# A change to a kernel

A Trainium2 kernel in Tile for eight cores. Each change is traced through the code before it is run; then its result is given, and at the end why.

## The inputs

From the reference program:

~~~python
D_MODEL = 1024
BATCH = 1
SEQ = 256
DEPTH = 1
ATTN_HEADS = 8
HEAD_DIM = 64
ATTN_WIDTH = ATTN_HEADS * HEAD_DIM
CONV_GROUPS = 8
CONV_CH = D_MODEL - ATTN_WIDTH
MIX_WIDTH = ATTN_WIDTH + CONV_CH
IN_COLS = 3 * ATTN_WIDTH + 2 * CONV_CH
CONV_KERNEL = 31
MOBA_BLOCK = 256
MOBA_TOPK = 3
Q_CHUNK = 128
NUM_BUCKETS = 32
MAX_DISTANCE = 128
D_FF = -(-8 * D_MODEL // (3 * 256)) * 256
RMS_EPS = 1e-6
LN_EPS = 1e-5
NEG_INF = -1e30
ATTN_SCALE = HEAD_DIM ** -0.5
kernel_name = 'hymba_moba_conformer_block'
_drawn_inputs = setup_float32
def setup_float32(seed: int = 0) -> dict:
    key = jax.random.key(0)
    ks = jax.random.split(key, 16)
    f32 = jnp.float32
    nrm = lambda k, shape, scale: jax.random.normal(k, shape, f32) * scale
    return {
        'x': jax.random.normal(ks[0], (BATCH, SEQ, D_MODEL), f32),
        'mix_norm_g': 1.0 + nrm(ks[1], (DEPTH, D_MODEL), 0.02),
        'w_in': nrm(ks[2], (DEPTH, D_MODEL, IN_COLS), D_MODEL ** -0.5),
        'rel_bias': nrm(ks[3], (NUM_BUCKETS, ATTN_HEADS), 0.5),
        'conv_w': nrm(ks[4], (DEPTH, CONV_KERNEL, CONV_CH), CONV_KERNEL ** -0.5),
        'conv_b': nrm(ks[5], (DEPTH, CONV_CH), 0.02),
        'conv_ln_g': 1.0 + nrm(ks[6], (DEPTH, CONV_CH), 0.02),
        'conv_ln_b': nrm(ks[7], (DEPTH, CONV_CH), 0.02),
        'w_out': nrm(ks[8], (DEPTH, MIX_WIDTH, D_MODEL), MIX_WIDTH ** -0.5),
        'ffn_norm_g': 1.0 + nrm(ks[9], (DEPTH, D_MODEL), 0.02),
        'w_gate': nrm(ks[10], (DEPTH, D_MODEL, D_FF), D_MODEL ** -0.5),
        'w_up': nrm(ks[11], (DEPTH, D_MODEL, D_FF), D_MODEL ** -0.5),
        'w_down': nrm(ks[12], (DEPTH, D_FF, D_MODEL), D_FF ** -0.5),
        'final_norm_g': 1.0 + nrm(ks[13], (D_MODEL,), 0.02),
    }
def setup_float32(seed=0):
    import zlib
    import numpy as np
    out = dict(_drawn_inputs(seed))
    spreads = {}
    factors = {'mix_norm_g': 4.926,
     'conv_b': 9.284,
     'conv_ln_g': 16.941,
     'conv_ln_b': 17.611,
     'ffn_norm_g': 4.177,
     'final_norm_g': 7.515}
    for name, (base, spread) in spreads.items():
        noise = np.random.default_rng([zlib.crc32(name.encode()), seed]).standard_normal(out[name].shape)
        drawn = base * np.exp(spread * noise) if base else spread * noise
        out[name] = __import__('jax').numpy.asarray(drawn.astype(out[name].dtype))
    for name, factor in factors.items():
        out[name] = (out[name] * factor).astype(out[name].dtype)
    return out
def setup_inputs():
    return {k: jnp.asarray(v).astype(jnp.bfloat16) for k, v in setup_float32(0).items()}
~~~

## The kernel

This version passes the check below. Lines that stand in the diff are not repeated here, as marked.

~~~python
import contextlib
import math
import ml_dtypes
import numpy as np
import concourse.bass as bass
from concourse import mybir
from concourse.kernels.custom_comms.operand import DstId, remote_transfer
from concourse.libnrt import PhysicalAddress, get_dma_mask_from_physical, logical_to_physical_core_id
BF = mybir.dt.bfloat16
F32 = mybir.dt.float32
ACT = mybir.ActivationFunctionType
OP = mybir.AluOpType
AX = mybir.AxisListType
AXES = ("core_a", "core_b", "hbm")
ALL = [list(range(8))]
NEG = -1e30
def input_shard_spec():
    return {
        "rel_bias": (None, AXES),
        "conv_w": (None, None, AXES),
        "conv_b": (None, AXES),
        "conv_ln_g": (None, AXES),
        "conv_ln_b": (None, AXES),
        "w_out": (None, None, AXES),
        "ffn_norm_g": (None, AXES),
        "w_gate": (None, None, AXES),
        "w_up": (None, None, AXES),
        "w_down": (None, AXES, None),
    }
def _bucket(d):
    if d < 16:
        return d
    v = 16 + int(np.float32(np.log(np.float32(d) / np.float32(16))) / np.float32(math.log(8.0)) * np.float32(16))
# ... lines 34 to 55 stand in the diff
            tc.add_manual_dep(inst.ins, e.ins.name,
                              mybir.DependencyInfo(mybir.DependencyClass.Sync, mybir.DependencyReason.DATA),
                              reason="load pacing")
    with tc.sbuf_pool(name="sb", bufs=1) as sb, tc.psum_pool(name="pp", bufs=7) as pp, \
            tc.psum_pool(name="pd", bufs=1) as pdm, \
            nc.allow_non_contiguous_dma(reason="small vectors and head slices"):
        def T(name, shape, dt=F32):
            return sb.tile(shape, dt, name=name)
# ... lines 64 to 87 stand in the diff
            nc.sync.dma_start(out=xt[:, 1], in_=ins["x"][0, 128:256, :])
# ... lines 89 to 157 stand in the diff
                    i2[:].unsqueeze(1).to_broadcast([128, hi - lo, 64]),
                    wt[:, lo:hi].unsqueeze(2).to_broadcast([128, hi - lo, 64]),
                    OP.mult,
                )
            def xpose(i, lo, n):
                ps = P("ps_xT", BF)
                for k in range(n):
                    nc.tensor.transpose(ps[:, 128 * k:128 * k + 128], xt[:, i, 128 * (lo + k):128 * (lo + k) + 128], ident)
                return ps
            def evict(i, lo, n, ps):
                nc.vector.tensor_tensor(
                    xT[:, lo:lo + n, 128 * i:128 * i + 128],
                    ps[:, 0:128 * n].rearrange("p (k t) -> p k t", k=n),
                    g1[:, lo:lo + n].unsqueeze(2).to_broadcast([128, n, 128]),
                    OP.mult,
# ... lines 173 to 230 stand in the diff
            def gather(name, src, **pat):
                cc.remote_dma_broadcast_einops(coll_tiles[name][:], src, remote_sem=sem[name], **pat)
            def to_rank0(name, src):
                for arm in tc.SwitchCoreId([mybir.EngineType.Pool], n=256):
                    rank = arm.logical % 8
                    dst = logical_to_physical_core_id(arm.logical - rank, arm.node_id_4 & 1, trn_type="TRN2")
                    pa = PhysicalAddress.from_phys(dst)
                    mask = get_dma_mask_from_physical(arm.pa.phys, dst)
                    free = [e for e in range(16) if mask >> e & 1]
                    per = len(free) // 8
                    cc.remote_dma_fused([
                        remote_transfer(
                            dst_ids=[DstId(rid=pa.rid, pnc=pa.pnc)],
                            dma_engine_mask=sum(1 << e for e in free[per * j:per * j + per]),
                            remote_sem=sem[name].sem,
                            src=src[16 * j:16 * j + 16, :],
                            dst=coll_tiles[name][16 * rank:16 * rank + 16, 128 * j:128 * j + 128],
                        ) for j in range(8)])
                    if rank == 0:
                        total = 0
                        for q in range(8):
                            sp = logical_to_physical_core_id(arm.logical + q, arm.node_id_4 & 1, trn_type="TRN2")
                            total += bin(get_dma_mask_from_physical(sp, dst)).count("1") // 8 * 8
                        cc.wait_inc(sem[name], total, acquire=[coll_tiles[name][:]])
# ... lines 255 to 368 stand in the diff
                                     start=True, stop=True)
                nc.scalar.copy(pT[i][:, 0:128 * (i + 1)], ps[:, 0:128 * (i + 1)])
            def collect(i):
                ps = P("ps_o")
# ... lines 373 to 489 stand in the diff
                    pd_in = T("pd_in%d%d" % (i, c), [128, 512], BF)
                    for e in range(2):
                        lo = 512 * c + 256 * e
                        ps = P("ps_d")
                        for m in range(3):
                            nc.tensor.matmul(ps[:, 0:256], lhsT=aT[0:kk[m], m, tok], rhs=wd[0:kk[m], m, lo:lo + 256],
                                             start=(m == 0), stop=(m == 2))
                        if e == 0:
                            nc.vector.tensor_scalar(pd_in[:, 0:256], ps[:, 0:256], r2[:, i:i + 1], None, OP.mult)
                        else:
                            nc.scalar.activation(pd_in[:, 256:512], ps[:, 0:256], ACT.Copy, scale=r2[:, i:i + 1])
                    gather("pd%d%d" % (i, c), pd_in[:], rearrange="R (S p) f -> S (R p) f")
            def final(i):
                hr = arrive("hr%d" % i)
                ps = P("ps_f")
                nc.tensor.matmul(ps[:, 0:128], lhsT=hr[:].rearrange("f s p -> f (s p)"), rhs=ident, start=True, stop=False)
                for c in range(2):
                    pd = arrive("pd%d%d" % (i, c))
                    for j in range(4):
# ... lines 509 to 539 stand in the diff
            for i in range(2):
                nc.sync.dma_start(out=out[0, 128 * i:128 * i + 128, :], in_=coll_tiles["o%d" % i][:])
~~~

## The check

Each version is built for the chip and then run in the instruction-level simulator with its race detector on. The run must end, and the outputs must be finite and agree with the reference within bounds. A version can fail by a data race, a semaphore race, a deadlock, NaN or inf, wrong values, a read of memory that it has not written, or a refusal by the build. The simulator fills memory that was never written with NaN and refuses most reads of bytes that still belong to an earlier tile. Tile gives a tile its slot at its first write; tiles of one tag take their slots in the order in which the code first writes them, while other ready work may be reordered; a deadlock over slots is found when the kernel is built. The race detector takes semaphore waits and drains, with what follows from them, as order. Queue order serves between TensorE's matmuls and transposes, except in the row-tile case below; on another engine it does not order a compute instruction's write after an earlier compute instruction's read, whatever the distance. It also counts as data races, when nothing orders them, two engines on one PSUM bank and 32-partition quadrant, reads included; two matmuls from different row tiles of one tiling mode into one bank and quadrant; and two Pool instructions in which different Q7 cores both read or both write the same 16 partitions, the cores being counted from each operand's start partition. A wait on an engine's compute instruction covers its earlier compute instructions. Most reads of SBUF or PSUM bytes last written under another tensor's name are refused, padding included.

## Change 1, to the kernel above

~~~diff
--- before.py
+++ after.py
@@ -34,22 +34,20 @@
     return min(v, 31)
 def _consts():
     p = np.arange(128)
-    a = np.zeros((128, 16), np.float32)
-    a[p, p % 16] = 1.0
-    b = np.zeros((128, 128), np.float32)
-    b[p, 127 - p] = 1.0
-    oh = np.zeros((32, 384), np.float32)
+    a = np.zeros((128, 144), np.float32)
+    a[p, 127 - p] = 1.0
+    a[p, 128 + p % 16] = 1.0
+    oh = np.zeros((32, 256), np.float32)
     for j in range(256):
         oh[_bucket(255 - j), j] = 1.0
-    return [t.astype(ml_dtypes.bfloat16) for t in (a, b, oh)]
+    return [t.astype(ml_dtypes.bfloat16) for t in (a, oh)]
 def kernel(tc, ins, outs):
     nc = tc.nc
     out = outs[0]
     pid = nc.sync.partition_id()
     pid_act = nc.scalar.partition_id()
-    ca_np, cb_np, oh_np = _consts()
+    ca_np, oh_np = _consts()
     ca_d = nc.inline_tensor(ca_np, name="const_a")
-    cb_d = nc.inline_tensor(cb_np, name="const_b")
     oh_d = nc.inline_tensor(oh_np, name="const_oh")
     def after(inst, *events):
         for e in events:
@@ -64,24 +62,18 @@
         def P(name, dt=F32):
             return pp.tile([128, 512 if dt == F32 else 1024], dt, name=name, tag="ps")
         coll_tiles = {}
-        coll_tiles["st"] = T("st_all", [128, 8, 12])
         for i in range(2):
+            coll_tiles["st%d" % i] = T("st_all%d" % i, [128, 8, 6])
             coll_tiles["mx%d" % i] = T("mx_all%d" % i, [128, 8, 128], BF)
             coll_tiles["hg%d" % i] = T("hg_all%d" % i, [128, 8, 128], BF)
+            coll_tiles["ss%d" % i] = T("ss_all%d" % i, [128, 8, 1])
             coll_tiles["hr%d" % i] = T("hr_all%d" % i, [128, 8, 16], BF)
-            coll_tiles["ss%d" % i] = T("ss_all%d" % i, [128, 8, 1])
             for c in range(2):
                 coll_tiles["pd%d%d" % (i, c)] = T("pd_all%d%d" % (i, c), [128, 512], BF)
             coll_tiles["o%d" % i] = T("o_all%d" % i, [128, 1024], BF)
         names = list(coll_tiles)
         with tc.manual_schedule(), contextlib.ExitStack() as stack:
             nc.scalar.preload_act_table(ACT.Exp)
-            dmy = T("dmy", [128, 512], BF)
-            nc.vector.memset(dmy[:], 0.0)
-            dps = pdm.tile([128, 512], F32, name="dps")
-            def warm(n, cols=512):
-                for _ in range(n):
-                    nc.tensor.matmul(dps[:, 0:cols], lhsT=dmy[:, 0:128], rhs=dmy[:, 0:cols], start=True, stop=True)
             xt = T("xt", [128, 2, 1024], BF)
             for h in range(2):
                 nc.sync.dma_start(out=xt[:, 0, 512 * h:512 * h + 512], in_=ins["x"][0, 0:128, 512 * h:512 * h + 512])
@@ -89,69 +81,74 @@
             g1row = T("g1row", [8, 128], BF)
             nc.gpsimd.dma_start(out=g1row[:], in_=ins["mix_norm_g"][0].rearrange("(k p) -> k p", p=128))
             wtmp = T("wtmp", [32, 64], BF)
+            nc.gpsimd.dma_start(out=wtmp[0:31], in_=ins["conv_w"][0])
             w_ag = T("w_ag", [128, 2, 8, 64], BF)
             w_qk = T("w_qk", [128, 8, 2, 64], BF)
             w_v = T("w_v", [128, 8, 64], BF)
             wv5 = ins["w_in"][0].rearrange("(k p) (g h c) -> p k g h c", p=128, g=5, h=8)
             def wslice(g, pid=pid):
                 return wv5[:, :, g, bass.ds(pid, 1), :].rearrange("p k h c -> p k (h c)")
-            ident_f = T("ident_f", [128, 128])
-            nc.gpsimd.memset(ident_f[:], 0.0)
-            nc.gpsimd.affine_select(out=ident_f[:], in_=ident_f[:], compare_op=OP.not_equal, fill=1.0,
+            identp = T("identp", [128, 384], BF)
+            nc.vector.memset(identp[:], 0.0)
+            dmy = T("dmy", [128, 512], BF)
+            nc.vector.memset(dmy[:], 0.0)
+            dps = pdm.tile([128, 512], F32, name="dps")
+            def warm(n, cols=512):
+                for _ in range(n):
+                    nc.tensor.matmul(dps[:, 0:cols], lhsT=dmy[:, 0:128], rhs=dmy[:, 0:cols], start=True, stop=True)
+            ident = identp[:, 128:256]
+            nc.gpsimd.affine_select(out=ident, in_=ident, compare_op=OP.not_equal, fill=1.0,
                                     base=0, pattern=[[-1, 128]], channel_multiplier=1)
-            nc.gpsimd.dma_start(out=wtmp[0:31], in_=ins["conv_w"][0])
-            anti = T("anti", [32, 2, 32], BF)
+            anti = T("anti", [32, 32], BF)
             nc.gpsimd.memset(anti[:], 0.0)
-            for a in range(2):
-                nc.gpsimd.affine_select(out=anti[:, a], in_=anti[:, a], compare_op=OP.not_equal, fill=1.0,
-                                        base=-30 - a, pattern=[[1, 32]], channel_multiplier=1)
-            mhalf = T("mhalf", [128, 4])
+            nc.gpsimd.affine_select(out=anti[:], in_=anti[:], compare_op=OP.not_equal, fill=1.0,
+                                    base=-30, pattern=[[1, 32]], channel_multiplier=1)
+            mhalf = T("mhalf", [128, 1])
             nc.gpsimd.memset(mhalf[:], -0.5)
-            nc.gpsimd.memset(coll_tiles["o1"][:], 0.0)
             vrow = T("vrow", [1, 320], BF)
             nc.scalar.dma_start(out=w_ag[:, 1], in_=wslice(4, pid_act))
             nc.scalar.dma_start(out=w_ag[:, 0], in_=wslice(3, pid_act))
+            nc.scalar.dma_start(out=w_qk[:, :, 0], in_=wslice(0, pid_act))
             rel = T("rel", [32, 1], BF)
             nc.sync.dma_start(out=rel[:], in_=ins["rel_bias"][:, :])
-            oh = T("oh", [32, 384], BF)
+            oh = T("oh", [32, 256], BF)
             nc.sync.dma_start(out=oh[:], in_=oh_d[:, :])
             nc.sync.dma_start(out=vrow[:, 0:64], in_=ins["conv_b"][0:1, :])
-            nc.sync.dma_start(out=w_qk[:, :, 0], in_=wslice(0))
             nc.sync.dma_start(out=w_qk[:, :, 1], in_=wslice(1))
+            nc.sync.dma_start(out=w_v[:], in_=wslice(2))
             nc.sync.dma_start(out=vrow[:, 64:128], in_=ins["conv_ln_g"][0:1, :])
             nc.sync.dma_start(out=vrow[:, 128:192], in_=ins["conv_ln_b"][0:1, :])
-            nc.sync.dma_start(out=w_v[:], in_=wslice(2))
-            cb = T("cb", [128, 128], BF)
-            nc.sync.dma_start(out=cb[:], in_=cb_d[:, :])
-            nc.sync.dma_start(out=vrow[:, 192:320], in_=ins["ffn_norm_g"][0:1, :])
-            ident_t = T("ident", [128, 128], BF)
-            ident = ident_t[:]
-            nc.vector.tensor_copy(ident, ident_f[:])
-            i2 = T("i2", [128, 64], BF)
-            for a in range(2):
-                nc.vector.tensor_copy(i2[64 * a:64 * a + 64, :], ident_f[64 * a:64 * a + 64, 64 * a:64 * a + 64])
-            U = T("U", [128, 144], BF)
-            nc.vector.memset(U[:, 0:16], 0.0)
-            eps = T("eps", [128, 1])
-            nc.vector.memset(eps[:], 1e-6)
-            ones_f = T("ones_f", [128, 1])
-            nc.vector.memset(ones_f[:], 1.0)
+            cst = T("cst", [128, 144], BF)
+            nc.sync.dma_start(out=cst[:], in_=ca_d[:, :])
+            cb, e16 = cst[:, 0:128], cst[:, 128:144]
+            for i in range(2):
+                nc.vector.memset(coll_tiles["o%d" % i][:], 0.0)
+            U = T("U", [128, 288], BF)
+            nc.vector.memset(U[:, 0:32], 0.0)
+            ones_c = T("ones_c", [128, 1], BF)
+            nc.vector.memset(ones_c[:], 1.0)
             ones_r = T("ones_r", [1, 128], BF)
             nc.vector.memset(ones_r[:], 1.0)
             half_r = T("half_r", [1, 128], BF)
             nc.vector.memset(half_r[:], 0.5)
+            eps = T("eps", [128, 1])
+            nc.vector.memset(eps[:], 1e-6)
             erow = T("erow", [1, 384], BF)
-            nc.vector.memset(erow[:], NEG)
-            nc.vector.memset(coll_tiles["o0"][:], 0.0)
-            warm(5)
+            nc.vector.memset(erow[:, 256:384], NEG)
+            i2 = T("i2", [128, 64], BF)
+            for a in range(2):
+                nc.vector.tensor_copy(i2[64 * a:64 * a + 64, :], ident[64 * a:64 * a + 64, 64 * a:64 * a + 64])
+            ident_h = T("ident_h", [128, 128], BF)
+            nc.vector.tensor_scalar(ident_h[:], ident, 0.5, None, OP.mult)
+            warm(4)
             g1 = T("g1", [128, 8])
             ssx = T("ssx", [128, 2])
             junk = T("junk", [128, 1024], BF)
             xT = T("xT", [128, 8, 256], BF)
             r = T("r", [128, 2])
             re = T("re", [128, 2])
-            wdiag = T("wdiag", [128, 32, 64], BF)
-            wt = T("wt", [128, 32], BF)
+            wdiag = T("wdiag", [128, 16, 64], BF)
+            wt = T("wt", [128, 16], BF)
             def diag(eng, lo, hi):
                 eng.tensor_tensor(
                     wdiag[:, lo:hi, :],
@@ -173,58 +170,28 @@
                 )
             def rstd1(i):
                 nc.gpsimd.tensor_scalar(re[:, i:i + 1], ssx[:, i:i + 1], 4e-6, None, OP.add)
-                nc.gpsimd.tensor_tensor(r[:, i:i + 1], re[:, i:i + 1], mhalf[:, 0:1], OP.pow)
+                nc.gpsimd.tensor_tensor(r[:, i:i + 1], re[:, i:i + 1], mhalf[:], OP.pow)
             for i in range(2):
                 nc.scalar.activation(junk[:], xt[:, i], ACT.Square, scale=1.0 / 16, accum_out=ssx[:, i:i + 1])
+            x0a = xpose(0, 0, 4)
             ps = P("ps_g1", BF)
             nc.tensor.transpose(ps[:, 0:8], g1row[:], ident[0:8, 0:8])
             nc.vector.tensor_copy(g1[:], ps[:, 0:8])
-            x0a = xpose(0, 0, 4)
+            x0b = xpose(0, 4, 4)
+            evict(0, 0, 4, x0a)
+            evict(0, 4, 4, x0b)
             ps_w = P("ps_wt")
             for a in range(2):
-                nc.tensor.matmul(ps_w[64 * a:64 * a + 64, 0:32], lhsT=wtmp[0:31, :], rhs=anti[0:31, a],
-                                 start=True, stop=True)
-            x0b = xpose(0, 4, 4)
-            evict(0, 0, 4, x0a)
-            nc.vector.tensor_copy(wt[:], ps_w[:, 0:32])
+                nc.tensor.matmul(ps_w[64 * a:64 * a + 64, 0:16], lhsT=wtmp[0:31, :],
+                                 rhs=anti[0:31].rearrange("j (s h) -> j h s", h=2)[:, a], start=True, stop=True)
+            nc.vector.tensor_copy(wt[:], ps_w[:, 0:16])
             rstd1(0)
-            diag(nc.gpsimd, 4, 7)
-            evict(0, 4, 4, x0b)
+            diag(nc.gpsimd, 0, 8)
+            rstd1(1)
+            diag(nc.gpsimd, 8, 16)
             x1a = xpose(1, 0, 4)
-            x1c = xpose(1, 6, 2)
-            x1b = xpose(1, 4, 2)
-            for k in range(2):
-                nc.scalar.activation(xT[:, 6 + k, 128:256], x1c[:, 128 * k:128 * k + 128], ACT.Copy, scale=g1[:, 6 + k:7 + k])
+            x1b = xpose(1, 4, 4)
             evict(1, 0, 4, x1a)
-            evict(1, 4, 2, x1b)
-            rstd1(1)
-            diag(nc.vector, 0, 4)
-            diag(nc.gpsimd, 7, 20)
-            diag(nc.gpsimd, 20, 32)
-            ps_rel = P("ps_rel")
-            nc.tensor.matmul(ps_rel[0:1, 0:384], lhsT=rel[:], rhs=oh[:], start=True, stop=True)
-            nc.scalar.copy(erow[:, 0:256], ps_rel[0:1, 0:256])
-            bias = T("bias", [128, 256], BF)
-            esrc = erow[:]
-            esrc = bass.AP(esrc.tensor, esrc.offset, [list(esrc.ap[0]), [1, 128], [1, 256]])
-            nc.sync.dma_start(out=bias[:], in_=esrc)
-            wo = T("wo", [128, 8, 128], BF)
-            for b in range(2):
-                nc.sync.dma_start(out=wo[64 * b:64 * b + 64], in_=ins["w_out"][0, 512 * b:512 * b + 512, :].rearrange(
-                    "(r p) n -> p r n", p=64))
-            xres = T("xres", [128, 2, 128], BF)
-            nc.sync.dma_start(out=xres[:], in_=ins["x"][0].rearrange("(i p) (s n) -> p i s n", p=128, s=8)[
-                :, :, bass.ds(pid, 1), :].rearrange("p i s n -> p i (s n)"))
-            e16_t = T("e16", [128, 16], BF)
-            nc.sync.dma_start(out=e16_t[:], in_=ca_d[:, :])
-            e16 = e16_t[:]
-            wg = T("wg", [128, 8, 352], BF)
-            wu = T("wu", [128, 8, 352], BF)
-            def load_gu(t, n, q):
-                return nc.sync.dma_start(out=t[:, 2 * q:2 * q + 2],
-                                         in_=ins[n][0, 256 * q:256 * q + 256, :].rearrange("(r p) n -> p r n", p=128))
-            gu = [(wg, "w_gate", q) for q in range(4)] + [(wu, "w_up", q) for q in range(4)]
-            load_gu(*gu[0])
             cc = stack.enter_context(tc.collective(
                 replica_groups=ALL, shared_outs=[t[:] for t in coll_tiles.values()], sems=len(names)))
             sem = dict(zip(names, cc.sems))
@@ -255,114 +222,88 @@
             def arrive(name):
                 cc.wait_inc(sem[name], 16, acquire=[coll_tiles[name][:]])
                 return coll_tiles[name]
-            pu_ps = P("ps_uT")
-            pgs, pas = [], []
-            for i in range(2):
-                for g, lst in ((1, pgs), (0, pas)):
+            def glu_mm(i):
+                lst = []
+                for g in (1, 0):
                     ps = P("ps_glu")
                     for k in range(8):
                         nc.tensor.matmul(ps[:, 0:64], lhsT=xT[:, k, 128 * i:128 * i + 128], rhs=w_ag[:, g, k],
                                          start=(k == 0), stop=(k == 7))
                     lst.append(ps)
+                return lst
             uu = []
-            for i in range(2):
+            def glu_act(i, pg, pa):
                 th = T("th%d" % i, [128, 64])
-                nc.scalar.activation(th[:], pgs[i][:, 0:64], ACT.Tanh, scale=r[:, i:i + 1])
+                nc.scalar.activation(th[:], pg[:, 0:64], ACT.Tanh, scale=r[:, i:i + 1])
                 ar = T("ar%d" % i, [128, 64])
-                nc.vector.tensor_scalar(ar[:], pas[i][:, 0:64], r[:, i:i + 1], None, OP.mult)
+                nc.vector.tensor_scalar(ar[:], pa[:, 0:64], r[:, i:i + 1], None, OP.mult)
                 u = T("u%d" % i, [128, 64], BF)
                 nc.vector.scalar_tensor_tensor(u[:], th[:], 1.0, ar[:], OP.add, OP.mult)
                 uu.append(u)
-            ps_R = P("ps_R")
-            for i in range(2):
-                nc.tensor.matmul(ps_R[:, 128 * i:128 * i + 128], lhsT=r[:, i:i + 1].to_broadcast([128, 128]),
-                                 rhs=ident_f[:], start=True, stop=True)
-            R = T("R", [128, 256])
-            nc.scalar.copy(R[:], ps_R[:, 0:256])
-            ps_qk = P("ps_qk")
-            def proj_qk(lo, hi):
-                for k in range(lo, hi):
-                    nc.tensor.matmul(ps_qk[:, 0:256], lhsT=w_qk[:, k].rearrange("p a b -> p (a b)"),
-                                     rhs=xT[:, k, :], start=(k == 0), stop=(k == 7))
-            proj_qk(0, 4)
-            for i in range(2):
-                for par in range(2):
-                    nc.tensor.matmul(pu_ps[64 * par:64 * par + 64, 64 * i:64 * i + 64], lhsT=uu[i][:],
-                                     rhs=ident.rearrange("p (m h) -> p h m", h=2)[:, par], start=True, stop=True)
-            nc.vector.tensor_copy(U[:, 16:144], pu_ps[:, 0:128])
-            proj_qk(4, 8)
-            ps_y = P("ps_y")
-            nc.tensor.matmul(ps_y[:, 0:128], lhsT=ones_r[:], rhs=vrow[:, 0:64].unsqueeze(1).to_broadcast([1, 2, 64]),
-                             start=True, stop=False)
-            for s in range(16):
-                nc.tensor.matmul(ps_y[:, 0:128], lhsT=U[:, 16 - s:144 - s],
-                                 rhs=wdiag[:, 2 * s:2 * s + 2, :].rearrange("p a b -> p (a b)"),
-                                 start=False, stop=(s == 15))
+            def u_transpose(i):
+                ps = P("ps_uT")
+                nc.tensor.matmul(ps[0:64, 0:128], lhsT=uu[i][:], rhs=ident, start=True, stop=True)
+                nc.tensor.matmul(ps[64:128, 0:128], lhsT=uu[i][:], rhs=identp[:, 127:255], start=True, stop=(i == 0))
+                if i == 1:
+                    nc.tensor.matmul(ps[64:128, 0:128], lhsT=uu[0][:], rhs=identp[:, 255:383], start=False, stop=True)
+                nc.vector.tensor_copy(U[:, 32 + 128 * i:160 + 128 * i], ps[:, 0:128])
+            ps_y, ygh, st_ev = [], [], []
+            def conv(i):
+                ps = P("ps_y")
+                nc.tensor.matmul(ps[:, 0:64], lhsT=ones_r[:], rhs=vrow[:, 0:64], start=True, stop=False)
+                for s in range(16):
+                    lo = 32 + 128 * i - 2 * s
+                    nc.tensor.matmul(ps[:, 0:64], lhsT=U[:, lo:lo + 128], rhs=wdiag[:, s], start=False, stop=(s == 15))
+                ps_y.append(ps)
+                st_in = T("st_in%d" % i, [128, 6])
+                st_ev.append(nc.vector.bn_stats(st_in[:], ps[:, 0:64]))
+                gather("st%d" % i, st_in[:], repeat="R p f -> S p R f")
+            qk = [T("qk%d" % i, [128, 128], BF) for i in range(2)]
+            v = T("v", [128, 2, 64], BF)
             qT = T("qT", [64, 256], BF)
             kT = T("kT", [64, 256], BF)
-            nc.vector.tensor_tensor(kT[:], ps_qk[64:128, 0:256], R[64:128, :], OP.mult)
-            nc.vector.scalar_tensor_tensor(qT[:], ps_qk[0:64, 0:256], 0.5, R[0:64, :], OP.mult, OP.mult)
-            st_in = T("st_in", [128, 12])
-            for h in range(2):
-                st_ev = nc.vector.bn_stats(st_in[:, 6 * h:6 * h + 6], ps_y[:, 64 * h:64 * h + 64])
-            gather("st", st_in[:], repeat="R p f -> S p R f")
-            pr = [T("pr%d" % i, [128, 256], BF) for i in range(2)]
-            sm = [T("sm%d" % i, [128, 2]) for i in range(2)]
-            dg = [T("dg%d" % i, [128, 128], BF) for i in range(2)]
-            nmax = [T("nmax%d" % i, [128, 1]) for i in range(2)]
-            ps_v3 = P("ps_v3")
-            for q in range(2):
-                nc.tensor.matmul(ps_v3[:, 128 * q:128 * q + 128], lhsT=half_r[:],
-                                 rhs=vrow[:, 64 + 64 * q:128 + 64 * q].unsqueeze(1).to_broadcast([1, 2, 64]),
-                                 start=True, stop=True)
-            v3 = T("v3", [128, 256])
-            nc.scalar.copy(v3[:], ps_v3[:, 0:256])
-            gh, bh = v3[:, 0:128], v3[:, 128:256]
-            scores = []
-            for i in range(2):
-                nk = 128 * (i + 1)
-                ps = P("ps_s")
-                nc.tensor.matmul(ps[:, 0:nk], lhsT=qT[:, 128 * i:128 * i + 128], rhs=kT[:, 0:nk],
-                                 start=True, stop=False)
-                nc.tensor.matmul(ps[:, 0:nk], lhsT=cb[:], rhs=bias[:, 256 - nk:256], start=False, stop=True)
-                scores.append(ps)
-            ygh = T("ygh", [128, 128])
-            nc.vector.tensor_tensor(ygh[:], ps_y[:, 0:128], gh, OP.mult)
-            def soften(i):
-                nk = 128 * (i + 1)
-                nc.vector.tensor_reduce(nmax[i][:], scores[i][:, 0:nk], AX.X, OP.max, negate=True)
-                nc.scalar.activation(pr[i][:, 0:nk], scores[i][:, 0:nk], ACT.Exp, bias=nmax[i][:],
-                                     accum_out=sm[i][:, 0:1])
-            soften(0)
-            ps_g2 = P("ps_g2")
-            nc.tensor.matmul(ps_g2[:, 0:1], lhsT=vrow[:, 192:320], rhs=ones_r[:, 0:1], start=True, stop=True)
-            v = T("v", [128, 2, 64], BF)
-            for i in range(2):
+            def qk_proj(i):
+                ps = P("ps_qk")
+                for k in range(8):
+                    nc.tensor.matmul(ps[:, 0:128], lhsT=xT[:, k, 128 * i:128 * i + 128],
+                                     rhs=w_qk[:, k].rearrange("p a b -> p (a b)"), start=(k == 0), stop=(k == 7))
+                nc.scalar.activation(qk[i][:], ps[:, 0:128], ACT.Copy, scale=r[:, i:i + 1])
+            def v_proj(i):
                 ps = P("ps_v")
                 for k in range(8):
                     nc.tensor.matmul(ps[:, 0:64], lhsT=xT[:, k, 128 * i:128 * i + 128], rhs=w_v[:, k],
                                      start=(k == 0), stop=(k == 7))
                 nc.scalar.activation(v[:, i], ps[:, 0:64], ACT.Copy, scale=r[:, i:i + 1])
-            g2 = T("g2", [128, 1])
-            nc.scalar.copy(g2[:], ps_g2[:, 0:1])
-            st = arrive("st")
-            mv = T("mv", [128, 2, 2])
-            for h in range(2):
-                nc.vector.bn_aggr(mv[:, :, h], st[:, :, 6 * h:6 * h + 6])
-            rs = T("rs", [128, 2])
-            nc.vector.tensor_scalar(rs[:], mv[:, 1], 1e-5, None, OP.add)
-            nc.gpsimd.tensor_tensor(rs[:], rs[:], mhalf[:, 0:2], OP.pow)
-            soften(1)
-            zz = T("zz", [128, 128])
-            for h in range(2):
-                c = slice(64 * h, 64 * h + 64)
-                nc.vector.scalar_tensor_tensor(zz[:, c], gh[:, c], mv[:, 0, h:h + 1], ygh[:, c], OP.mult, OP.subtract)
-            mx_in = T("mx_in", [128, 256], BF)
+            def qk_transpose(i):
+                ps = P("ps_qkT")
+                tok = slice(128 * i, 128 * i + 128)
+                nc.tensor.matmul(ps[0:64, 0:128], lhsT=qk[i][:, 0:64], rhs=ident_h[:], start=True, stop=True)
+                nc.tensor.matmul(ps[0:64, 128:256], lhsT=qk[i][:, 64:128], rhs=ident, start=True, stop=True)
+                nc.vector.tensor_copy(qT[:, tok], ps[0:64, 0:128])
+                nc.vector.tensor_copy(kT[:, tok], ps[0:64, 128:256])
+            pr = [T("pr%d" % i, [128, 256], BF) for i in range(2)]
+            sm = [T("sm%d" % i, [128, 2]) for i in range(2)]
+            dg = [T("dg%d" % i, [128, 128], BF) for i in range(2)]
+            nmax = [T("nmax%d" % i, [128, 1]) for i in range(2)]
             pT = [T("pT%d" % i, [128, 256], BF) for i in range(2)]
-            tz = T("tz", [128, 128])
-            def attend(i):
+            mx_in = [T("mx_in%d" % i, [128, 128], BF) for i in range(2)]
+            bias = T("bias", [128, 256], BF)
+            def score(i):
+                nk = 128 * (i + 1)
+                ps = P("ps_s")
+                nc.tensor.matmul(ps[:, 0:nk], lhsT=qT[:, 128 * i:128 * i + 128], rhs=kT[:, 0:nk],
+                                 start=True, stop=False)
+                nc.tensor.matmul(ps[:, 0:nk], lhsT=cb, rhs=bias[:, 256 - nk:256], start=False, stop=True)
+                return ps
+            def soften(i, ps):
+                nk = 128 * (i + 1)
+                nc.vector.tensor_reduce(nmax[i][:], ps[:, 0:nk], AX.X, OP.max, negate=True)
+                nc.scalar.activation(pr[i][:, 0:nk], ps[:, 0:nk], ACT.Exp, bias=nmax[i][:],
+                                     accum_out=sm[i][:, 0:1])
+            def scale_p(i):
                 nc.vector.reciprocal(sm[i][:, 1:2], sm[i][:, 0:1])
                 nc.vector.tensor_scalar(dg[i][:], ident, sm[i][:, 1:2], 2.0, OP.mult, OP.mult)
+            def attend(i):
                 ps = P("ps_pT")
                 for j in range(i + 1):
                     nc.tensor.matmul(ps[:, 128 * j:128 * j + 128], lhsT=pr[i][:, 128 * j:128 * j + 128], rhs=dg[i][:],
@@ -373,117 +314,156 @@
                 for j in range(i + 1):
                     nc.tensor.matmul(ps[0:64, 0:128], lhsT=v[:, j], rhs=pT[i][:, 128 * j:128 * j + 128],
                                      start=(j == 0), stop=(j == i))
-                nc.scalar.copy(mx_in[0:64, 128 * i:128 * i + 128], ps[0:64, 0:128])
+                nc.scalar.copy(mx_in[i][0:64, :], ps[0:64, 0:128])
+            mv = [T("mv%d" % i, [128, 2]) for i in range(2)]
+            rs = [T("rs%d" % i, [128, 2]) for i in range(2)]
+            zz = [T("zz%d" % i, [128, 64]) for i in range(2)]
+            tz = [T("tz%d" % i, [128, 64]) for i in range(2)]
+            mx_ev = []
+            def ln_a(i):
+                y = T("ygh%d" % i, [128, 64])
+                nc.vector.tensor_tensor(y[:], ps_y[i][:, 0:64], gh, OP.mult)
+                ygh.append(y)
+                st = arrive("st%d" % i)
+                nc.vector.bn_aggr(mv[i][:], st[:])
+                nc.vector.tensor_scalar(rs[i][:, 0:1], mv[i][:, 1:2], 1e-5, None, OP.add)
+                nc.gpsimd.tensor_tensor(rs[i][:, 1:2], rs[i][:, 0:1], mhalf[:], OP.pow)
+                nc.vector.scalar_tensor_tensor(zz[i][:], gh, mv[i][:, 0:1], ygh[i][:], OP.mult, OP.subtract)
+            def ln_b(i):
+                nc.vector.scalar_tensor_tensor(zz[i][:], zz[i][:], rs[i][:, 1:2], bh, OP.mult, OP.subtract)
+                nc.scalar.activation(tz[i][:], zz[i][:], ACT.Tanh, scale=-1.0)
+                su = T("su%d" % i, [128, 64], BF)
+                nc.vector.scalar_tensor_tensor(su[:], tz[i][:], 1.0, zz[i][:], OP.add, OP.mult)
+                ps = P("ps_su")
+                nc.tensor.matmul(ps[64:128, 0:128], lhsT=su[:], rhs=ident, start=True, stop=True)
+                mx_ev.append(nc.vector.tensor_scalar(mx_in[i][64:128, :], ps[64:128, 0:128], -1.0, None, OP.mult))
+            pg, pa = glu_mm(0)
+            glu_act(0, pg, pa)
+            ps_rel = P("ps_rel")
+            nc.tensor.matmul(ps_rel[0:1, 0:256], lhsT=rel[:], rhs=oh[:], start=True, stop=True)
+            nc.scalar.copy(erow[:, 0:256], ps_rel[0:1, 0:256])
+            esrc = erow[:]
+            esrc = bass.AP(esrc.tensor, esrc.offset, [list(esrc.ap[0]), [1, 128], [1, 256]])
+            nc.sync.dma_start(out=bias[:], in_=esrc)
+            nc.sync.dma_start(out=vrow[:, 192:320], in_=ins["ffn_norm_g"][0:1, :])
+            wo = T("wo", [128, 8, 128], BF)
+            for b in range(2):
+                nc.sync.dma_start(out=wo[64 * b:64 * b + 64], in_=ins["w_out"][0, 512 * b:512 * b + 512, :].rearrange(
+                    "(r p) n -> p r n", p=64))
+            xres = T("xres", [128, 2, 128], BF)
+            nc.sync.dma_start(out=xres[:], in_=ins["x"][0].rearrange("(i p) (s n) -> p i s n", p=128, s=8)[
+                :, :, bass.ds(pid, 1), :].rearrange("p i s n -> p i (s n)"))
+            u_transpose(0)
+            evict(1, 4, 4, x1b)
+            ps_v3 = P("ps_v3")
+            v3 = T("v3", [128, 128])
+            gh, bh = v3[:, 0:64], v3[:, 64:128]
+            conv(0)
+            nc.tensor.matmul(ps_v3[:, 0:128], lhsT=half_r[:], rhs=vrow[:, 64:192], start=True, stop=True)
+            nc.scalar.copy(v3[:], ps_v3[:, 0:128])
+            qk_proj(0)
+            pg, pa = glu_mm(1)
+            glu_act(1, pg, pa)
+            qk_transpose(0)
+            v_proj(0)
+            ln_a(0)
+            u_transpose(1)
+            s0 = score(0)
+            soften(0, s0)
+            conv(1)
+            ln_b(0)
+            scale_p(0)
+            qk_proj(1)
             attend(0)
-            for h in range(2):
-                c = slice(64 * h, 64 * h + 64)
-                nc.vector.scalar_tensor_tensor(zz[:, c], zz[:, c], rs[:, h:h + 1], bh[:, c], OP.mult, OP.subtract)
-            nc.scalar.activation(tz[:], zz[:], ACT.Tanh, scale=-1.0)
             collect(0)
+            gather("mx0", mx_in[0][:], repeat="R p f -> S p R f")
+            ln_a(1)
+            qk_transpose(1)
+            v_proj(1)
+            s1 = score(1)
+            soften(1, s1)
+            scale_p(1)
+            ln_b(1)
             attend(1)
-            su = T("su", [128, 128], BF)
-            nc.vector.scalar_tensor_tensor(su[:], tz[:], 1.0, zz[:], OP.add, OP.mult)
-            ps = P("ps_su")
-            for h in range(2):
-                nc.tensor.matmul(ps[64:128, 128 * h:128 * h + 128], lhsT=su[:, 64 * h:64 * h + 64], rhs=ident,
-                                 start=True, stop=True)
-            mx_ev = []
-            for i in range(2):
-                mx_ev.append(nc.vector.tensor_scalar(
-                    mx_in[64:128, 128 * i:128 * i + 128].rearrange("p (m h) -> p m h", h=2),
-                    ps[64:128, 0:256].rearrange("p (h m) -> p m h", h=2)[:, 64 * i:64 * i + 64], -1.0, None, OP.mult))
             collect(1)
-            nc.scalar.preload_act_table(ACT.Silu)
-            warm(2)
-            for n, a in enumerate(gu):
-                if n == 0:
-                    continue
-                d = load_gu(*a)
-                if n == 1:
-                    after(d, st_ev)
+            gather("mx1", mx_in[1][:], repeat="R p f -> S p R f")
+            ps_g2 = P("ps_g2")
+            nc.tensor.matmul(ps_g2[:, 0:1], lhsT=vrow[:, 192:320], rhs=ones_r[:, 0:1], start=True, stop=True)
+            g2 = T("g2", [128, 1])
+            nc.scalar.copy(g2[:], ps_g2[:, 0:1])
+            wg = T("wg", [128, 8, 352], BF)
+            wu = T("wu", [128, 8, 352], BF)
             wd = T("wd", [128, 3, 1024], BF)
+            def load_gu(t, n, q):
+                return nc.sync.dma_start(out=t[:, 2 * q:2 * q + 2],
+                                         in_=ins[n][0, 256 * q:256 * q + 256, :].rearrange("(r p) n -> p r n", p=128))
+            for q in range(4):
+                d = load_gu(wg, "w_gate", q)
+                if q == 0:
+                    after(d, st_ev[0])
+            for q in range(4):
+                d = load_gu(wu, "w_up", q)
+                if q == 0:
+                    after(d, mx_ev[0])
             wd_l = [nc.sync.dma_start(out=wd[:, 0], in_=ins["w_down"][0, 0:128, :])]
-            after(wd_l[0], mx_ev[1])
             wd_l.append(nc.sync.dma_start(out=wd[:, 1], in_=ins["w_down"][0, 128:256, :]))
             wd_l.append(nc.sync.dma_start(out=wd[0:96, 2], in_=ins["w_down"][0, 256:352, :]))
             g3 = T("g3", [128, 128], BF)
             nc.sync.dma_start(out=g3[:], in_=ins["final_norm_g"].rearrange("(j n) -> j n", j=8).unsqueeze(1).to_broadcast(
                 [8, 16, 128]))
-            R2 = T("R2", [128, 2, 128])
             r2 = T("r2", [128, 2])
-            for i in range(2):
-                gather("mx%d" % i, mx_in[:, 128 * i:128 * i + 128], repeat="R p f -> S p R f")
-            bones = T("bones", [128, 128])
+            bones = T("bones", [128, 128], BF)
             sel = T("sel", [128, 8, 128], BF)
-            nc.gpsimd.memset(sel[:], 0.0)
-            sel_d = sel[:]
-            sel_d = bass.AP(sel_d.tensor, sel_d.offset, [list(sel_d.ap[0]), [144, 8], [1, 16]])
-            nc.gpsimd.tensor_copy(sel_d, e16.unsqueeze(1).to_broadcast([128, 8, 16]))
-            nc.gpsimd.tensor_copy(bones[:].rearrange("p (j q) -> p j q", j=8), e16.unsqueeze(1).to_broadcast([128, 8, 16]))
-            hsq = []
-            for i in range(2):
+            hbs = []
+            def out_proj(i):
                 mx = arrive("mx%d" % i)
                 ps = P("ps_h")
                 nc.tensor.matmul(ps[:, 0:128], lhsT=xres[:, i], rhs=ident, start=True, stop=False)
                 for q in range(8):
                     nc.tensor.matmul(ps[:, 0:128], lhsT=wo[:, q], rhs=mx[:, q], start=False, stop=(q == 7))
                 hg_in = T("hg_in%d" % i, [128, 128], BF)
-                hg_ev = nc.vector.tensor_scalar(hg_in[:], ps[:, 0:128], g2[:], None, OP.mult)
-                sq = T("hsq%d" % i, [128, 128])
+                nc.vector.tensor_scalar(hg_in[:], ps[:, 0:128], g2[:], None, OP.mult)
+                gather("hg%d" % i, hg_in[:], repeat="R p f -> S p R f")
+                sq = T("hsq%d" % i, [128, 128], BF)
                 nc.scalar.activation(sq[:], ps[:, 0:128], ACT.Square, scale=1.0 / 32)
-                hsq.append(sq)
                 hb = T("hb%d" % i, [128, 128], BF)
                 nc.scalar.copy(hb[:], ps[:, 0:128])
-                gather("hg%d" % i, hg_in[:], repeat="R p f -> S p R f")
-                if i == 1:
-                    warm(2)
-                    after(wd_l[1], hg_ev)
-                    for t in range(2):
-                        ps = P("ps_ss")
-                        nc.tensor.matmul(ps[:, 0:1], lhsT=hsq[t][:], rhs=ones_f[:], start=True, stop=True)
-                        ss_in = T("ss_in%d" % t, [128, 1])
-                        nc.vector.tensor_scalar(ss_in[:], ps[:, 0:1], 1e-6 / 8, None, OP.add)
-                        gather("ss%d" % t, ss_in[:], repeat="R p f -> S p R f")
-                        hr_in = hbs + [hb]
-                        gather("hr%d" % t, hr_in[t][:].rearrange("p (s f) -> p s f", s=8), rearrange="R p S f -> S p R f")
-                else:
-                    hbs = [hb]
+                hbs.append(hb)
+                return sq
+            def ss_send(i, sq):
+                ps = P("ps_ss")
+                nc.tensor.matmul(ps[:, 0:1], lhsT=sq[:], rhs=ones_c[:], start=True, stop=True)
+                ss_in = T("ss_in%d" % i, [128, 1])
+                nc.vector.tensor_scalar(ss_in[:], ps[:, 0:1], 1e-6 / 8, None, OP.add)
+                gather("ss%d" % i, ss_in[:], repeat="R p f -> S p R f")
             def rstd2(i):
                 ssa = arrive("ss%d" % i)
                 q = r2[:, i:i + 1]
                 nc.vector.tensor_reduce(q, ssa[:].rearrange("p r o -> p (r o)"), AX.X, OP.add)
-                nc.gpsimd.tensor_tensor(q, q, mhalf[:, 0:1], OP.pow)
-            def bcast2(i):
-                ps = P("ps_R2")
-                nc.tensor.matmul(ps[:, 0:128], lhsT=r2[:, i:i + 1].to_broadcast([128, 128]), rhs=ident_f[:],
-                                 start=True, stop=True)
-                nc.vector.tensor_copy(R2[:, i], ps[:, 0:128])
+                nc.gpsimd.tensor_tensor(q, q, mhalf[:], OP.pow)
             kk = [128, 128, 96]
             aT = T("aT", [128, 3, 256], BF)
+            sg = [T("sg%d" % i, [128, 352]) for i in range(2)]
+            aa = [T("aa%d" % i, [128, 352], BF) for i in range(2)]
             def project(w, hg):
-                lst = []
+                ps = P("ps_gu")
+                for k in range(8):
+                    nc.tensor.matmul(ps[:, 0:352], lhsT=hg[:, k], rhs=w[:, k], start=(k == 0), stop=(k == 7))
+                return ps
+            def gate(i, pu):
+                for m in range(3):
+                    c = slice(128 * m, 128 * m + kk[m])
+                    nc.vector.tensor_tensor(aa[i][:, c], sg[i][:, c], pu[:, c], OP.mult)
+            def gate_transpose(i):
                 for m in range(3):
                     n = kk[m]
-                    ps = P("ps_gu")
-                    for k in range(8):
-                        nc.tensor.matmul(ps[0:n, 0:128], lhsT=w[:, k, 128 * m:128 * m + n], rhs=hg[:, k],
-                                         start=(k == 0), stop=(k == 7))
-                    lst.append(ps)
-                return lst
-            def silu(i, pgs):
-                sgs = []
-                for m in range(3):
-                    n = kk[m]
-                    gs = T("gs%d%d" % (i, m), [128, 128])
-                    nc.vector.tensor_tensor(gs[0:n], pgs[m][0:n, 0:128], R2[0:n, i], OP.mult)
-                    sg = T("sg%d%d" % (i, m), [128, 128])
-                    nc.scalar.activation(sg[0:n], gs[0:n], ACT.Silu)
-                    sgs.append(sg)
-                return sgs
-            def gate(i, sgs, pus):
-                for m in range(3):
-                    n = kk[m]
-                    nc.vector.tensor_tensor(aT[0:n, m, 128 * i:128 * i + 128], sgs[m][0:n], pus[m][0:n, 0:128], OP.mult)
+                    ps = P("ps_aT")
+                    nc.tensor.matmul(ps[0:n, 0:128], lhsT=aa[i][:, 128 * m:128 * m + n], rhs=ident, start=True, stop=True)
+                    dst = aT[0:n, m, 128 * i:128 * i + 128]
+                    if m == 1:
+                        nc.vector.tensor_copy(dst, ps[0:n, 0:128])
+                    else:
+                        nc.scalar.copy(dst, ps[0:n, 0:128])
             def down(i):
                 tok = slice(128 * i, 128 * i + 128)
                 for c in range(2):
@@ -509,31 +489,46 @@
                         nc.tensor.matmul(ps[:, 0:128], lhsT=sel[:, 4 * c + j], rhs=pd[:, 128 * j:128 * j + 128],
                                          start=False, stop=(c == 1 and j == 3))
                 sq = T("sq%d" % i, [128, 128])
-                sso = T("sso%d" % i, [128, 2])
-                nc.scalar.activation(sq[:], ps[:, 0:128], ACT.Square, scale=1.0 / 32, accum_out=sso[:, 0:1])
+                sso = T("sso%d" % i, [128, 1], BF)
+                with nc.allow_low_precision(reason="one bf16 rounding per block of a positive sum"):
+                    nc.scalar.activation(sq[:], ps[:, 0:128], ACT.Square, scale=1.0 / 32, accum_out=sso[:])
                 ps2 = P("ps_so2")
-                nc.tensor.matmul(ps2[:, 0:1], lhsT=bones[:], rhs=sso[:, 0:1], start=True, stop=True)
-                nc.scalar.activation(sso[:, 1:2], ps2[:, 0:1], ACT.Ln, bias=eps[:])
-                nc.scalar.activation(sso[:, 1:2], sso[:, 1:2], ACT.Exp, scale=-0.5)
+                nc.tensor.matmul(ps2[:, 0:1], lhsT=bones[:], rhs=sso[:], start=True, stop=True)
+                sd = T("sd%d" % i, [128, 2])
+                nc.scalar.activation(sd[:, 0:1], ps2[:, 0:1], ACT.Sqrt, bias=eps[:])
+                nc.vector.reciprocal(sd[:, 1:2], sd[:, 0:1])
                 o_in = T("o_in%d" % i, [128, 128], BF)
-                nc.vector.scalar_tensor_tensor(o_in[:], ps[:, 0:128], sso[:, 1:2], g3[:], OP.mult, OP.mult)
+                nc.vector.scalar_tensor_tensor(o_in[:], ps[:, 0:128], sd[:, 1:2], g3[:], OP.mult, OP.mult)
                 to_rank0("o%d" % i, o_in)
-            hg = [arrive("hg0"), None]
-            pg0 = project(wg, hg[0])
+            sq0 = out_proj(0)
+            ss_send(0, sq0)
+            nc.scalar.preload_act_table(ACT.Silu)
+            sq1 = out_proj(1)
+            after(wd_l[0], mx_ev[1])
+            hg0 = arrive("hg0")
+            pg0 = project(wg, hg0)
             rstd2(0)
+            nc.scalar.activation(sg[0][:], pg0[:, 0:352], ACT.Silu, scale=r2[:, 0:1])
+            ss_send(1, sq1)
+            for i in range(2):
+                gather("hr%d" % i, hbs[i][:].rearrange("p (s f) -> p s f", s=8), rearrange="R p S f -> S p R f")
+            nc.vector.memset(sel[:], 0.0)
+            sel_d = sel[:]
+            sel_d = bass.AP(sel_d.tensor, sel_d.offset, [list(sel_d.ap[0]), [144, 8], [1, 16]])
+            nc.vector.tensor_copy(sel_d, e16.unsqueeze(1).to_broadcast([128, 8, 16]))
+            nc.vector.tensor_copy(bones[:].rearrange("p (j q) -> p j q", j=8), e16.unsqueeze(1).to_broadcast([128, 8, 16]))
+            pu0 = project(wu, hg0)
+            gate(0, pu0)
+            hg1 = arrive("hg1")
             rstd2(1)
-            bcast2(0)
-            sg0 = silu(0, pg0)
-            pu0 = project(wu, hg[0])
-            gate(0, sg0, pu0)
-            hg[1] = arrive("hg1")
-            pg1 = project(wg, hg[1])
-            bcast2(1)
-            sg1 = silu(1, pg1)
-            nc.scalar.preload_act_table(ACT.Ln)
+            pg1 = project(wg, hg1)
+            nc.scalar.activation(sg[1][:], pg1[:, 0:352], ACT.Silu, scale=r2[:, 1:2])
+            gate_transpose(0)
+            pu1 = project(wu, hg1)
+            nc.scalar.preload_act_table(ACT.Sqrt)
+            gate(1, pu1)
             down(0)
-            pu1 = project(wu, hg[1])
-            gate(1, sg1, pu1)
+            gate_transpose(1)
             down(1)
             final(0)
             final(1)
~~~

### Trace

1. The diff in order.
   - `_consts` merges `a` and `b` into a [128,144] array; `oh` shrinks to 256 columns.
   - Collective tile `st` becomes `st0`/`st1` of [128,8,6], so `names` goes from 15 to 16.
   - `ident_f` is dropped; `identp` [128,384] holds `ident` in columns 128:256. `anti`, `mhalf` and `wdiag` shrink.
   - `U` becomes [128,288] in plain token order.
   - The front half is split by token half: GLU, conv, q/k, LayerNorm, attention, sends.
   - The FFN is computed token-major (`sg`, `aa`), then transposed into `aT`.
   - `hsq`, `bones` and `sso` become bf16; the last norm uses Sqrt and reciprocal.
   - PSUM stays at seven `ps` slots plus `dps`.

2. Constants. `a[p, 127 - p]` lands in `cst[:,0:128]`, which is `cb`; `a[p, 128 + p % 16]` is `e16`. Row p of `bias` is `erow[p:p+256]`; the greatest index is 127+255=382, under 384. Column 0:256 comes from `nc.scalar.copy`, 256:384 from the NEG memset. The `oh` columns 256:383 that vanished were not read by the old copy either.

3. Is `ident` complete before use, and is the padding written? `nc.vector.memset(identp[:], 0.0)` covers all 384 columns; the in-place `affine_select` on bf16 writes the diagonal, the same form as `anti` had. `i2`, `ident_h` and the transposes read afterwards under the same tile, which Tile's dependency tracking sees. No use of `ident_f`, `ones_f` or `R2` remains in the printed text.

4. Conv taps. `anti` has a one where p + col = 30. With `"j (s h) -> j h s"`, trip s, half a, gives `wt` = w[30-2s-a]. s=0: w[30], w[29]. s=7: w[16], w[15]. s=15: w[0], and for a=1 column 31, which is all zero over j=0..30. So the thirty-second tap is zero, as needed.

5. `U`. Upper half: column 32+t holds u[t]. Lower half uses `identp[:, 127:255]`, where column m is one at p=m-1, so it holds u[t-1]; m=0 reads zero padding. For i=1, `identp[:, 255:383]` is one only at p=127, m=0, adding u0[127] with `start=False`. That accumulates onto the same 64:128 quadrants opened by the `start=True` just before; the `ps[0:64]` matmul sits in other quadrants, so no bits are lost. conv(0): lo=32 at s=0, 18 at s=7, 2 at s=15; reads 2..159. conv(1): lo=160, 146, 130; last column 287. `nc.vector.memset(U[:, 0:32], 0.0)` and two 128-column copies cover everything. The sum is w[30-2s]u[t-2s] plus w[29-2s]u[t-2s-1], the causal convolution.

6. Scales. `ssx` is four times the mean square, so r is half the true factor. q gets 0.5·r through `ident_h`, k gets r: product 1/8, which is ATTN_SCALE. v gets r and `dg` carries 2.0. The GLU's (1+tanh)·a·r is a·sigmoid. LayerNorm: zz = -(normed)/2, tanh with scale -1, then -1.0 at eviction gives SiLU.

7. Do two `start=True` groups in one bank of `ps_qkT` harm each other? Both write quadrants 0 and 1, columns 0:128 and 128:256. The second clears the first's bits, but the Trainium skill's PSUM page says bits are cleared, not data, and neither group accumulates afterwards. The values survive. Both copies are on VectorE.

8. Do PSUM slots deadlock? Counting first writes: x0a 1, g1 2, x0b 3, wt 4, x1a 5, x1b 6, glu 7-8, rel 9, uT 10, y0 11, v3 12, qk 13, glu 14-15, qkT 16, v 17, uT 18. The long-held x1b is freed by `evict(1, 4, 4, x1b)` in code before write 13. y0 is freed by the `ygh` multiply, first line of `ln_a(0)`, before write 18; that needs only `v3`, already copied. Next: s0 19, y1 20, su 21, qk 22, pT 23, o 24, qkT 25, v 26, s1 27. y1 is read by `ln_a(1)`, before 25. In the FFN, pg0, ss1, pu0, pg1, three aT and pu1 are each drained by earlier code or by ACT/DVE work that needs no later slot. `ps_v3 = P(...)` is called before y0 but written after it, and takes its slot then. No cycle appears.

9. Collective order. st0 is gathered in conv(0), awaited in ln_a(0); st1 in conv(1), awaited in ln_a(1). mx0 and mx1 are sent before either arrival; hg0, ss0 before `hg0 = arrive`; hg1, ss1 before their waits; hr before final. Each `arrive` waits for 16 on its own semaphore, so split increments cannot meet another's wait. `sems=len(names)` follows the extra name. How `cc` provides sixteen stands in omitted lines.

10. Manual dependencies. `after(d, st_ev[0])`, `after(d, mx_ev[0])` and `after(wd_l[0], mx_ev[1])` each name an instruction emitted before the DMA. None of those events needs `wg`, `wu` or `wd`, so the SP queue drains.

11. Could `o1`'s memset, moved to VectorE, race with remote writes on rank 0? It precedes on that queue the `bn_stats` feeding rank 0's st0 send; every other core's later `to_rank0` follows arrivals of those sends. A wait on an engine's compute instruction covers its earlier compute instructions.

12. FFN. `project`: 352 fp32 columns are 1408 bytes, in one bank; lhsT `hg[:, k]` is [feature, token], rhs `w[:, k]`. Silu scales by `r2[:, i:i+1]`, now per token partition. `gate` writes 0:128, 128:256, 256:352, all that `gate_transpose` reads; the last transpose fills 96 partitions, as `down` reads. `gate` has one PSUM input. The missing r2 factor on `pu` is applied in `down`.

13. Final norm. `sso` in bf16 is the accumulator, inside `nc.allow_low_precision`, and matches bf16 `bones`. Each block rounds by at most 2^-9, halved by the root, so the output shifts below its own bf16 step. `eps` is still memset; Sqrt is preloaded after the last Silu, and Copy and Square are fillers in every table set per the Trainium skill's ScalarE page. Would a bf16 `accum_out` be refused? The context names exactly that case; the skill does not say more.

14. Pool races. All operands of Pool's compute instructions (`rs`, `mhalf`, `wdiag` and `ident` among them) start at partition 0, so each core keeps its own partitions. `sel` and `bones` moved to VectorE; the hand-built step 144 over eight reaches column 8·128-1 exactly, inside the memset tile.

15. Weighing: no certain or possible fault was found. The riskiest new accesses are the bf16 accumulator, covered by `allow_low_precision`, and the shifted `identp` accumulation, closed by the full memset and its `start=False`. The forecast is that the version should pass, with residual doubt over builder rules and the omitted collective setup.

Verdict before the run: it passes the check (chance of passing: 80 in 100).

### Result

The version passed the check.

## Why change 1 passed

A near version read memory that it had not written, or went out of bounds:

~~~text
concourse.bass_interp.WorkerFailure: Worker process crashed during simulation: 1 (exit code 1), 2 (exit code 1), 3 (exit code 1), 4 (exit code 1), 5 (exit code 1), 6 (exit code 1), 7 (exit code 1), 8 (exit code 1)
Worker 1 raised RuntimeError: Attempt to read data for sbuf tensor v3_305 (id: 83) accessed memory that's uninitialized
(The other workers' errors are in this exception's `raised`, and on stderr.)
~~~

From that version to this one:

~~~diff
--- before.py
+++ after.py
@@ -259,7 +259,4 @@
                 st_ev.append(nc.vector.bn_stats(st_in[:], ps[:, 0:64]))
                 gather("st%d" % i, st_in[:], repeat="R p f -> S p R f")
-                y = T("ygh%d" % i, [128, 64])
-                nc.vector.tensor_tensor(y[:], ps[:, 0:64], gh, OP.mult)
-                ygh.append(y)
             qk = [T("qk%d" % i, [128, 128], BF) for i in range(2)]
             v = T("v", [128, 2, 64], BF)
@@ -325,4 +322,7 @@
             mx_ev = []
             def ln_a(i):
+                y = T("ygh%d" % i, [128, 64])
+                nc.vector.tensor_tensor(y[:], ps_y[i][:, 0:64], gh, OP.mult)
+                ygh.append(y)
                 st = arrive("st%d" % i)
                 nc.vector.bn_aggr(mv[i][:], st[:])
~~~

The order between writing and reading `v3` could most easily have broken. Change 1 moves `v3` into the middle of the new sequence: `conv(0)` is called first, then `nc.tensor.matmul(ps_v3[:, 0:128], ...)`, then `nc.scalar.copy(v3[:], ps_v3[:, 0:128])`. Here `gh` is `v3[:, 0:64]`.

In the near version, `conv` itself held `nc.vector.tensor_tensor(y[:], ps[:, 0:64], gh, OP.mult)`. At `conv(0)` that read comes before `v3` has any writer in the program, so no read-after-write edge can be recorded; the later copy can only be ordered after the read. Hence the message: a read of `v3_305` "accessed memory that's uninitialized". The message names the tensor but no instruction; that multiply is the only instruction that the two versions place differently, and in both of them every other read of `v3` stands after the copy.

The passing version puts the multiply at the head of `ln_a`. `ln_a(0)` is called after the copy, so its read depends on it. The late read is safe for PSUM too: `ps_y[0]` is the eleventh `ps` tile written, and `ln_a(0)` stands before the eighteenth, which with seven slots is the first that can need its slot. The kernel before the change also copied `v3` before its `ygh` multiply. The rule comes from the message and the code: for most reads, this multiply's among them, a tile must be written, in program order, before it is read.

On a chip. No chip run of this version is shown, and a pass in the simulator leaves that open.

The trace in hindsight. Step 8 decided it: it places the `ygh` multiply in `ln_a(0)` and says it "needs only `v3`, already copied", which is the order the near version lacked. It does so in passing, as part of a slot count that recounts correctly, and step 15 names other accesses as riskiest.

Step 13 is false in "Copy and Square are fillers in every table set per the Trainium skill's ScalarE page": that page lists relu, copy, identity and abs; it does not name square there. Its "at most 2^-9" is false too: bf16 keeps eight significant bits, so one rounding can move a value by up to about 2^-8 of itself. Halved by the root that is about 2^-9, so the step's conclusion, a shift below the output's own bf16 step, still holds.

Step 13's doubt over a bf16 `accum_out` being refused was left to a guess, and the pass settles it for the builder. Step 9 is false where it says that how `cc` provides sixteen "stands in omitted lines", and step 15 repeats it: the diff prints the `tc.collective` call with `sems=len(names)` and `sem = dict(zip(names, cc.sems))`. Whether sixteen are granted is not decided in the kernel's code; the pass settles that for the builder.

To carry over. When a change reorders helper calls or moves a constant's load, check for each helper's first call that every tile it reads through a closure name, such as `gh`, already has its writer earlier in program order.
